# A change to a kernel

A Trainium2 kernel in raw Bass. Each change is traced through the code before it is run; then its result is given, and at the end why.

## The inputs

From the reference program:

~~~python
D_MODEL = 1024
BATCH = 1
SEQ = 256
DEPTH = 1
DEC_BATCH = 8
DEC_SEQ = 1
PAST_LEN = 1024
PAGE_SIZE = 128
SSM_EXPAND = 2
D_INNER = SSM_EXPAND * D_MODEL
SSM_HEAD_DIM = 64
SSM_HEADS = D_INNER // SSM_HEAD_DIM
SSM_GROUPS = 4
SSM_HEADS_PER_GROUP = SSM_HEADS // SSM_GROUPS
D_STATE = 128
CONV_WIDTH = 4
CONV_DIM = D_INNER + 2 * SSM_GROUPS * D_STATE
SSD_CHUNK = 128
ATTN_HEAD_DIM = 64
HEADS_PER_DIL_GROUP = 4
DIL_GROUPS = ((128, 1), (512, 4), (2048, 16))
N_ATTN_HEADS = HEADS_PER_DIL_GROUP * len(DIL_GROUPS)
ATTN_WIDTH = N_ATTN_HEADS * ATTN_HEAD_DIM
ATTN_OUT_WIDTH = HEADS_PER_DIL_GROUP * ATTN_HEAD_DIM
PROJ_SIZES = (D_INNER, CONV_DIM, SSM_HEADS, ATTN_WIDTH, ATTN_WIDTH, ATTN_WIDTH, D_MODEL, D_MODEL)
D_IN_PROJ = D_INNER + CONV_DIM + SSM_HEADS + 3 * ATTN_WIDTH + 2 * D_MODEL
N_EXPERTS = 32
TOP_K = 4
D_FF = D_MODEL
SWIGLU_LIMIT = 7.0
SWIGLU_ALPHA = 1.702
MOE_BLOCK = 128
ALPHA = (2.0 * DEPTH) ** 0.25
BETA = (8.0 * DEPTH) ** -0.25
~~~

The reference program's inputs, by name, type and shape:

~~~text
x_prompt: float32 [1, 256, 1024]
x_sample: float32 [8, 1, 1024]
state_ssm: float32 [1, 8, 32, 64, 128]
state_conv: float32 [1, 8, 3, 3072]
cache_kv_w128: float32 [1, 8, 128, 2, 4, 64]
cache_kv_w512: float32 [1, 8, 512, 2, 4, 64]
cache_kv_w2048: float32 [1, 8, 2048, 2, 4, 64]
w_in: float32 [1, 1024, 9504]
conv_w: float32 [1, 4, 3072]
conv_b: float32 [1, 3072]
dt_bias: float32 [1, 32]
a_log: float32 [1, 32]
d_skip: float32 [1, 32]
ssm_norm_g: float32 [1, 2048]
w_out_ssm: float32 [1, 2048, 1024]
w_out_attn: float32 [1, 256, 1024]
w_out: float32 [1, 1024, 1024]
ln1_g: float32 [1, 1024]
ln1_b: float32 [1, 1024]
w_router: float32 [1, 1024, 32]
b_router: float32 [1, 32]
w_gate_up: float32 [1, 32, 1024, 2048]
b_gate_up: float32 [1, 32, 2048]
w_down: float32 [1, 32, 1024, 1024]
b_down: float32 [1, 32, 1024]
ln2_g: float32 [1, 1024]
ln2_b: float32 [1, 1024]
~~~

## The kernel

This version passes the check below. Parts that the changes do not touch are left out, as marked.

~~~python
from contextlib import ExitStack
import numpy as np
import concourse.bass as bass
from concourse import mybir
F32 = mybir.dt.float32
F32R = mybir.dt.float32r
I32 = mybir.dt.int32
U32 = mybir.dt.uint32
ALU = mybir.AluOpType
ACT = mybir.ActivationFunctionType
X = mybir.AxisListType.X
P = 128
D = 1024
KT = D // P
TP, TS = 256, 8
T = TP + TS
# ... lines 17 to 20 left out
ZT, XT, QT, GT = 16, 24, 18, 16
# ... lines 22 to 24 left out
NT = 74
DT_COL = INNER + CONV_DIM
NH, DH, HG = 12, 64, 4
# ... lines 28 to 36 left out
BLK = 64
MAX_OV = 16
MAX_BLK = NE + MAX_OV
CH = 2048
RING = 5
HL = 4
N_PROJ = 37
N_SSM, N_ATT, N_OUT = 8, 1, 4
# ... lines 45 to 51 left out
NQ, QW = 4, 32
def bc(ap, shape):
    return ap.broadcast_to(shape)
def build(nc, x_prompt, x_sample, state_ssm, state_conv, cache_kv_w128, cache_kv_w512, cache_kv_w2048, w_in,
# ... lines 56 to 64 left out
    def S(name):
        if name not in sems:
            sems[name] = keep.enter_context(nc.semaphore(name))
        return sems[name]
    class Chain:
        def __init__(self, eng, name):
            self.eng, self.sem, self.n = eng, S(name), 0
        def then(self, ins):
            self.n = self.n + 1
            ins.then_inc(self.sem, 1)
            self.eng.wait_ge(self.sem, self.n)
    with keep:
# ... lines 77 to 79 left out
        bank = [psum[:, i, :] for i in range(8)]
# ... lines 81 to 92 left out
        def reached(name):
            s, names = next((s, names) for s, names in STAGES.items() if name in names)
            return S(s), names.index(name) + 1
# ... lines 96 to 104 left out
        with ExitStack() as raw:
            wlow = sb(raw, "wlow", [P, RING, CH], F32R)
        wnat = sb(keep, "wnat", [P, RING, CH])
# ... lines 108 to 117 left out
        def place(words, name, shape, dt=F32):
            with ExitStack() as spot:
                if words:
                    sb(spot, name + "_gap", [P, words])
                return sb(spot, name, shape, dt)
        SM, XB = 0, 912
        QK = XB + XT * T
        ZA = QK + QT * T
        SA = ZA + ZT * T
        XX = SA + 7680
# ... lines 128 to 140 left out
        gates = place(SA, "gates", [P, GT, T])
# ... lines 142 to 145 left out
        x_tok = place(ZA, "x_tok", [P, 3, D])
# ... lines 147 to 151 left out
        rows = place(SA, "rows", [29, CONV_DIM])
        dts = place(SA + 3072, "dts", [HEADS, 8, T])
        bgu_rows = place(SA + 5184, "bgu_rows", [P, 4, P])
        gn_rows = place(SA + 7232, "gn_rows", [ZT, P])
        ctmp = place(HA + 4096, "ctmp", [P, 3, 2, T])
        acb = place(SA, "acb", [P, 3, HPG, P])
        xdt = place(SA + 3072, "xdt", [P, 2, 512])
        xw = place(SA + 4096, "xw", [P, 2, 512])
        btok = place(SA + 5120, "btok", [P, 2, P])
        cbm = place(SA + 5376, "cbm", [P, 2, P])
        ctile = place(SA + 5632, "ctile", [P, HPG, P])
        s0 = place(SA + 6656, "s0", [P, 512])
        hT = place(SA + 7168, "hT", [P, 512])
# ... lines 165 to 177 left out
        rel = place(XB + 4992, "rel", [P, 3 * P])
        ast = place(XB + 5376, "ast", [P, 8, 2, NH])
        pT = place(XB + 5568, "pT", [P, 2, 3 * P])
        reli = relw[:, 0, :].bitcast(I32)
        relb = relw[:, 1, :].bitcast(I32)
        pa = place(HA + 4096, "pa", [P, NH, 3 * P])
        keys01 = place(HA, "keys01", [P, 2, TS, 256])
        vsel2 = place(HA, "vsel2", [P, TS, 256])
        qk = place(QK, "qk", [P, 2, 3, 256])
        pj = place(QK + 1536, "pj", [P, TS, 3, QW])
        sown = place(QK + 2304, "sown", [P, 2, 256])
        own_head = place(QK + 2816, "own_head", [P, NQ])
        own_token = place(QK + 2824, "own_token", [P, NQ])
        qkvs = place(SA + 4224, "qkvs", [TS, QT, P])
        qsplit = place(SA + 4224, "qsplit", [P, 768], F32R)
        oT = place(SA + 6528, "oT", [P, 2, T])
        sst = place(SA + 7056, "sst", [TS, 8, NH])
        stok = place(SA + 7152, "stok", [P, NH, TS])
        sback = place(SA + 7344, "sback", [TS, P])
        vsel1 = place(HA + 2048, "vsel1", [P, TS, 256])
        ss = place(QK + 2832, "ss", [TS, NH, P + 1])
# ... lines 199 to 204 stand in the diff
        wmx = place(XX, "wmx", [P, 2, CH])
        wmh = place(XX + 2 * CH, "wmh", [P, 4, CH])
        lns = place(XX + 6 * CH, "lns", [QW + TS, 2, 512])
        bdn = place(XX + 6 * CH, "bdn", [P, D])[BLK:BLK + NE, :]
        moe = ExitStack()
        xres = sb(moe, "xres", [P, 3, D])
        lnp = sb(moe, "lnp", [P, 2, D])
        fifth_a = sb(moe, "fifth_a", [P, CH])
        sb(moe, "moe_gap", [P, QK - 6144 - D])
        x1 = sb(moe, "x1", [P, 3, D])
        lg = sb(moe, "lg", [P, 3, NE])
        bw = sb(moe, "bw", [P, NE])
        mx = sb(moe, "mx", [P, 3, 8])
        ix = sb(moe, "ix", [P, 3, 8], U32)
        ixf = sb(moe, "ixf", [P, 3, 8])
        gate = sb(moe, "gate", [P, 3, TOPK])
        gsum = sb(moe, "gsum", [P, 3])
        with ExitStack() as behind:
            hu = sb(behind, "hu", [P, 2, KT * QW])
        with ExitStack() as behind:
            ysamp = sb(behind, "ysamp", [QW + TS, 512])
# ... lines 226 to 238 left out
        with ExitStack() as behind:
            gtok = sb(behind, "gtok", [P, TP])
# ... lines 241 to 265 left out
        part_cols = (slice(0, P), slice(P + TS, T), slice(P, P + TS))
        moe.close()
        hturn = place(0, "hturn", [P, 2 * 2 * KT * QW])
        hb = place(D, "hb", [P, 2 * 2 * KT * QW])
        orow_last = place(D, "orow_last", [P, 512])
        gtok_last = place(D + 512, "gtok_last", [P, TP])
        gsam_last = place(D + 512 + TP, "gsam_last", [P, BLK])
        sg = place(2 * D, "sg", [P, 2, KT * QW])
        hst = place(2 * D + 512, "hst", [P, KT, 2, QW])
# ... lines 275 to 280 left out
        def raw_ready(eng, n):
            eng.wait_ge(S(f"raw_landed{n % RING}"), 16 * (n // RING + 1))
        def native_slot(i):
            return (i + 2) % RING
        def native_ready(eng, i):
            eng.wait_ge(S(f"native_landed{native_slot(i)}"), 16 * (i // RING + 1))
        def half_of(ring, m):
            return ring[:, (m // 2) % RING, :].rearrange("p (k n) -> p k n", k=KT)[:, :, (m % 2) * P:(m % 2) * P + P]
# ... lines 289 to 300 left out
        a_scratch = nc.dram_tensor("a_scratch", (HEADS, TP), F32, kind="Internal").ap()
        x_scratch = nc.dram_tensor("x_scratch", (ZT, P, TS), F32, kind="Internal").ap()
        y_scratch = nc.dram_tensor("y_scratch", (ZT, P, TS), F32, kind="Internal").ap()
        def by_pool(m):
            return 30 <= m < 58
        def lows_before(m):
            return sum(by_pool(i) == by_pool(m) for i in range(m + 1))
        def ssm_part(ring, n):
            return ring[:, native_slot(n // 2), (n % 2) * (CH // 2):(n % 2 + 1) * (CH // 2)]
        def cached(gi, kv):
            w, d = DIL[gi]
            n = min(P, PAST // d)
            v = caches[gi][0].rearrange("b (j d) t h e -> j b d t (h e)", d=d)
            return n, v[P - n:P, :, 0, kv, :]
        SSM_SPLIT = (2, 3, 6, 7, 10, 11, 14, 15)
        def ssm_high(n):
            return (wsh[:, 0, :], wsh[:, 1, :], wsh2[:, :])[SSM_SPLIT.index(n) % 3]
        SPLIT_ACT = ("w2", "w3", "z2", "z3", "w6", "w7", "w10", "w11", "w14", "w15")
        SPLIT_DVE = ("z2", "w2", "z3", "w3", "w6", "w7", "w10", "w11", "w14", "w15")
        def high_ready(eng, what):
            eng.wait_ge(S("high_done"), NT + SPLIT_ACT.index(what) + 1)
        def low_ready(eng, what):
# ... lines 323 to 328 stand in the diff
        def in_halves(m):
            return m % PLACES in SPLIT_PLACES
        def moe_half(m, a_):
            if m % PLACES == SPLIT_PLACES[0]:
                return (fifth_a, fifth_b)[a_][:, :]
            if m % PLACES == SPLIT_PLACES[1]:
                return (wnat[:, 4, :], spare[:, 2, :])[a_]
            return moe_slot(m)[:, a_, :]
        def moe_sem(m):
            return S(f"moe_in{m % PLACES}")
        def moe_landed(eng, m, rep=0):
            parts = 2 if in_halves(m) else 1
            eng.wait_ge(moe_sem(m), 16 * parts * (m // PLACES + 1) + 16 * parts * rep)
        def first_chunk(b):
            return PAIR * b - 2
        def gate_up_done(eng, b):
            eng.wait_ge(S("chunk_used"), GU_CH if isinstance(b, int) and b == 0 else PAIR * b + 2)
        block = keep.enter_context(nc.Block())
        @block.sync
        def _(sp):
# ... lines 349 to 383 left out
            for u in range(N_PROJ):
# ... lines 385 to 418 left out
                elif u == 17:
                    with nc.allow_non_contiguous_dma(reason="eight tokens"):
                        sp.wait_ge(S("conv_done"), 12)
                        sp.dma_start(by_feature(x_scratch), xbc[:, X0:X0 + ZT, TP:T]).then_inc(S("xs_out"), 16)
# ... lines 423 to 435 left out
            def native(i):
# ... lines 437 to 440 left out
                dst = wnat[:, native_slot(i), :]
                if i < N_SSM:
                    pair, half = divmod(i, 2)
                    dst = dst.rearrange("p (k c) -> p k c", k=KT)
                    src = w_out_ssm[0, half * D:half * D + D, pair * 256:pair * 256 + 256].rearrange("(k p) c -> p k c", p=P)
                elif i == N_SSM:
                    dst = dst.rearrange("p (a c) -> p a c", a=2)
                    src = w_out_attn[0].rearrange("(a p) c -> p a c", p=P)
                else:
                    r = 256 * (i - N_SSM - N_ATT)
                    dst = dst.rearrange("p (a c) -> p a c", a=2)
                    src = w_out[0, r:r + 256, :].rearrange("(a p) c -> p a c", p=P)
                sp.dma_start(dst, src).then_inc(S(f"native_landed{native_slot(i)}"), 16)
# ... lines 454 to 459 left out
            for gi, (w, _) in enumerate(DIL):
                for kv in range(2):
# ... lines 462 to 465 left out
                    else:
                        sp.dma_start(prompt_kv[gi][0, 0, w - TP:w, kv].rearrange("(t p) h e -> p t (h e)", p=P),
# ... lines 468 to 470 left out
            for i in range(RING, N_SSM + N_ATT + N_OUT):
                native(i)
                move_cache(next(pieces))
                if i < N_SSM:
                    move_cache(next(pieces))
                elif i == N_SSM:
# ... lines 477 to 480 left out
            def gate_up(m, e, j):
                rows_ = wgu[bass.ds(e, 1), j * 256:(j + 1) * 256, :]
                if in_halves(m):
                    for a_ in range(2):
                        sp.dma_start(moe_half(m, a_), rows_.rearrange("e (p a) n -> p (e a) n", a=2)[:, a_, :]).then_inc(
                            moe_sem(m), 16)
                else:
                    sp.dma_start(moe_slot(m).rearrange("p a n -> p (a n)"), rows_.rearrange(
                        "e (p a) n -> p (e a n)", a=2)).then_inc(moe_sem(m), 16)
            def down(m, e, j):
                rows_ = wdn[bass.ds(e, 1), j * 512:(j + 1) * 512, :]
                if in_halves(m):
                    for a_ in range(2):
                        sp.dma_start(moe_half(m, a_).rearrange("p (a n) -> p a n", a=2), rows_.rearrange(
                            "e (p a) n -> p (e a) n", a=4)[:, 2 * a_:2 * a_ + 2, :]).then_inc(moe_sem(m), 16)
                else:
                    sp.dma_start(moe_slot(m).rearrange("p a n -> p (a n)"), rows_.rearrange(
# ... lines 498 to 500 left out
            for m in range(10):
                if m == 2:
                    for piece in pieces:
                        move_cache(piece)
                    sp.wait_ge(S("native_used"), N_SSM)
                elif m == 5:
                    sp.wait_ge(S("branch_b"), KT // 2)
                    sp.wait_ge(S("native_used"), N_SSM + 1)
                elif m == 6:
                    sp.wait_ge(S("native_used"), N_SSM + 3)
                elif m == 7:
                    sp.wait_ge(S("mix_psum"), 3)
# ... lines 513 to 545 left out
            for a_ in range(2):
                sp.dma_start(moe_half(m, a_).rearrange("p (a n) -> p a n", a=2), wdn[bass.ds(last, 1), 0:512, :].rearrange(
                    "e (p a) n -> p (e a) n", a=4)[:, 2 * a_:2 * a_ + 2, :]).then_inc(moe_sem(m + a_), 16)
            sp.wait_ge(S("chunk_used"), m + 2 - PLACES)
            quarter = moe_slot(m + 1).rearrange("p a (c n) -> p (a c) n", c=2)
            for i, c in enumerate((slice(0, 2), slice(2, 3), slice(3, 4))):
                sp.dma_start(quarter[:, c, :], wdn[bass.ds(last, 1), 512:1024, :].rearrange(
                    "e (p a) n -> p (e a) n", a=4)[:, c, :]).then_inc(S(f"moe_last{i}"), 16)
            for t in range(2):
                for half in range(2):
                    cols = slice(512 * half, 512 * half + 512)
                    sp.wait_ge(S("y_ready"), 2 * t + half + 1)
                    sp.dma_start(y_prompt[0, t * P:(t + 1) * P, cols], x1[:, t, cols]).then_inc(S("y_out"), 16)
            sp.wait_ge(S("y_out"), 64)
        @block.gpsimd
        def _(pool):
# ... lines 562 to 584 left out
            def low(m):
                if by_pool(m):
                    pool.wait_ge(S("high_done"), m + 1)
                    g.tensor_tensor(half_of(wlow, m), half_of(wraw, m), high_of(m).bitcast(F32),
                                    ALU.subtract).then_inc(S("low_pool"), 1)
# ... lines 590 to 624 left out
            for gi, (w, _) in enumerate(DIL):
                if w > TP:
                    dst = prompt_kv[gi][0, 0, 0:w - TP].rearrange("(p a) t h e -> p a (t h e)", p=P)
                    g.dma_start(dst, bc(zero[:, :].unsqueeze(1), [P, (w - TP) // P, 512])).then_inc(
                        S("zeros_out"), 16)
            pool.wait_ge(S("native_used"), N_SSM)
            g.memset(blkbase[:, :], 0.0).then_inc(S("pool_z"), 1)
            g.tensor_tensor(strict[:, :], later[:, :], ident[:, :], ALU.subtract).then_inc(S("ecol_ready"), 1)
# ... lines 633 to 645 left out
            def row_in_block(n, e):
                g.tensor_tensor(sl[:, :], slot[:, :, bass.ds(e, 1)].rearrange("p t e -> p (t e)"),
                                bc(blkbase[:, 0:1], [P, 3]), ALU.subtract).then_inc(S("sl_ready"), 1)
# ... lines 649 to 674 left out
        def _(act):
# ... lines 676 to 680 left out
            def high(m):
# ... lines 682 to 684 left out
                a.activation(high_of(m), half_of(wraw, m), ACT.Copy).then_inc(S("high_done"), 1)
            raw_ready(act, 0)
            a.activation(high_of(0)[:, 0:4, :], half_of(wraw, 0)[:, 0:4, :], ACT.Copy).then_inc(S("high_done"), 1)
# ... lines 688 to 697 left out
            def slot(m):
# ... lines 699 to 713 left out
                else:
                    a.activation(gates[:, m - G_AT, :], out, ACT.Sigmoid).then_inc(S("bank_free"), 1)
                if m + HL < NT:
# ... lines 717 to 720 left out
            for u in range(XT // 2):
# ... lines 722 to 729 left out
                if u == 1:
                    act.wait_ge(*reached("acum_ready"))
                    a.activation(dts[:, 4, 0:TP], dts[:, 4, 0:TP], ACT.Exp, scale=-1.0).then_inc(S("dt_exp"), 1)
                    a.activation(hcol[:, 4:5], acum[:, 1, P - 1:P], ACT.Exp).then_inc(S("dt_exp"), 1)
                    a.activation(dts[:, 7, 8:16], dts[:, 3, TP:T], ACT.Exp).then_inc(S("dt_exp"), 1)
# ... lines 735 to 836 left out
            def ssm_split(n):
                native_ready(act, n // 2)
                at = SSM_SPLIT.index(n)
# ... lines 840 to 843 left out
                a.activation(ssm_high(n), ssm_part(wnat, n), ACT.Copy).then_inc(S("high_done"), 1)
            def norm_split(gi):
                act.wait_ge(S("zz_ready"), gi + 1)
                a.activation(zhi[:, 4 * gi:4 * gi + 4, :], zz[:, 4 * gi:4 * gi + 4, :], ACT.Copy).then_inc(S("high_done"), 1)
# ... lines 848 to 901 left out
                    act.wait_ge(*reached("sarg_ready"))
                    a.activation(ss[:, :, :], ss[:, :, :], ACT.Exp).then_inc(stage("sexp_done"), 1)
            act.wait_ge(*reached("ssum_ready"))
            a.activation(sst[:, 3, :], sst[:, 2, :], ACT.Ln).then_inc(stage("sln_done"), 1)
            act.wait_ge(*reached("sdiff_ready"))
            a.activation(sst[:, 5, :], sst[:, 5, :], ACT.Exp).then_inc(stage("sw_done"), 1)
            act.wait_ge(*reached("pj_psum"))
            act.wait_ge(*reached("pj_clear"))
            for gi, (_, d) in enumerate(DIL):
                n = min(P, PAST // d)
                a.activation(pj[0:n, :, gi, 0:HG].rearrange("p b h -> p h b"),
                             bank[0][0:n, 32 * gi:32 * gi + 32].rearrange("p (h b) -> p h b", b=TS),
                             ACT.Copy).then_inc(S("pj_ready"), 1)
            act.wait_ge(S("oT_ready"), 3)
            act.wait_ge(S("kv_out"), 16 * 12)
            act.dma_start(xres[:, 0:2, :], x_prompt[0].rearrange("(t p) d -> p t d", p=P)).then_inc(S("xres_in"), 16)
            act.dma_start(xres[0:TS, 2, :], x_sample.rearrange("b s d -> (b s) d")).then_inc(S("xres_in"), 16)
            act.dma_start(lnp[:, 0, :], ln1_g.broadcast_to([P, D])).then_inc(S("xres_in"), 16)
            act.dma_start(lnp[:, 1, :], ln1_b.broadcast_to([P, D])).then_inc(S("xres_in"), 16)
            act.dma_start(bdn[:, :], b_down[0]).then_inc(S("router_in"), 16)
            def deviation(t, nth, r=None):
# ... lines 923 to 928 stand in the diff
            a.activation(x1T[2][:, :, :], bank[5][:, 0:KT * TS].rearrange("p (k i) -> p k i", k=KT), ACT.Copy).then_inc(
                S("x1T_ready"), 1)
            act.wait_ge(S("x1T_psum"), 2)
            a.activation(x1T[0][:, :, :], psum[:, 6:8, :].rearrange("p b (k i) -> p (b k) i", i=P), ACT.Copy).then_inc(
                S("x1T_ready"), 1)
            act.wait_ge(*reached("lpart0_psum"))
            a.activation(lpart[:, 0:P + TS], bank[4][:, 0:P + TS], ACT.Copy).then_inc(S("lpart_ready"), 1)
            deviation(1, 2)
            for half in range(2):
                act.wait_ge(S("x1T_psum"), 3 + half)
                a.activation(x1T[1][:, 4 * half:4 * half + 4, :], bank[half].rearrange("p (k i) -> p k i", i=P),
                             ACT.Copy).then_inc(S("x1T_ready"), 1)
            act.wait_ge(*reached("lpart1_psum"))
            a.activation(lpart[:, P + TS:T], bank[2][:, 0:P], ACT.Copy).then_inc(S("lpart_ready"), 1)
            act.wait_ge(*reached("gdiff_ready"))
            a.activation(gate[:, :, :], gate[:, :, :], ACT.Exp).then_inc(stage("gexp_done"), 1)
            act.wait_ge(S("x1_done"), 6)
            act.dma_start(lnp[:, 0, :], ln2_g.broadcast_to([P, D])).then_inc(S("ln2_in"), 16)
            act.dma_start(lnp[:, 1, :], ln2_b.broadcast_to([P, D])).then_inc(S("ln2_in"), 16)
            for i, row in enumerate((ln2_g, ln2_b)):
                for half, (at, n) in enumerate(((0, QW), (QW, TS))):
# ... lines 950 to 965 left out
            def gate_rows(b, at=2, tok=gtok, sam=gsam):
                act.wait_ge(S("gt_done"), b + 1)
                a.activation(tok[:, :], bank[at][:, 0:TP], ACT.Copy)
                a.activation(sam[0:BLK, 0:TS], bank[at][0:BLK, TP:T], ACT.Copy)
                a.activation(sam[BLK:P, QW:QW + TS], bank[at][BLK:P, TP:T], ACT.Copy).then_inc(S("gt_ready"), 1)
# ... lines 971 to 986 left out
            own.then(a.activation(st[:, 12:13], st[:, 0:1], ACT.Copy, scale=-1.0 / D))
            deviation(0, 3)
            own.then(a.activation(hturn[:, :], both, ACT.Square, bias=st[:, 12:13], accum_out=st[:, 1:2]))
            own.then(a.activation(st[:, 14:15], st[:, 1:2], ACT.Copy, scale=1.0 / D, bias=EPS))
# ... lines 991 to 1001 left out
        def _(dve):
            v = nc.vector
            own = Chain(dve, "dve_chain")
            for k in range(KT):
                dve.wait_ge(S("xh_done"), k + 1)
                v.tensor_tensor(xl[:, k, :], bank[(k + 4) % 8][:, 0:T], xh[:, k, :].bitcast(F32), ALU.subtract).then_inc(
                    S("xl_done"), 1)
            def low(m):
                if by_pool(m):
                    return
                dve.wait_ge(S("high_done"), m + 1)
                v.tensor_tensor(half_of(wlow, m), half_of(wraw, m), high_of(m).bitcast(F32), ALU.subtract).then_inc(
                    S("low_done"), 1)
            raw_ready(dve, 0)
            own.then(v.tensor_copy(high_of(0)[:, 4:8, :], half_of(wraw, 0)[:, 4:8, :]))
            dve.wait_ge(S("high_done"), 1)
            for ks in (slice(0, 4), slice(4, 8)):
                v.tensor_tensor(half_of(wlow, 0)[:, ks, :], half_of(wraw, 0)[:, ks, :],
                                high_of(0)[:, ks, :].bitcast(F32), ALU.subtract).then_inc(
                                    *((stage("low_half"), 1) if ks.start == 0 else (S("low_done"), 1)))
            low(1)
            dve.wait_ge(*reached("wdt_high"))
            v.tensor_tensor(wdt_l[:, :, :], wdt[:, :, :], wdt_h[:, :, :].bitcast(F32), ALU.subtract).then_inc(
# ... lines 1025 to 1046 left out
            for c in range(2):
                last = v.tensor_scalar(dts[:, 4, c * P:(c + 1) * P], acum[:, c, :], acum[:, c, P - 1:P], None,
                                       ALU.subtract)
            last.then_inc(stage("acum_ready"), 1)
            v.tensor_copy(dts[:, 7, 0:8], dts[:, 2, TP:T]).then_inc(S("dt_ready"), 1)
# ... lines 1052 to 1056 left out
            v.tensor_tensor(dts[:, 5, 0:TP], dts[:, 4, 0:TP], dts[:, 2, 0:TP], ALU.mult).then_inc(S("dt_ready"), 1)
            v.tensor_scalar(dts[:, 6, 0:HEADS], ident[0:HEADS, 0:HEADS], hcol[:, 4:5], None, ALU.mult).then_inc(
                S("dt_ready"), 1)
            def convolve(u):
# ... lines 1061 to 1063 left out
                for m in range(1, CW):
                    for k in range(2):
                        t = ctmp[:, u % 3, k, :]
                        last = v.scalar_tensor_tensor(out=t[:, m:TP], in0=xbc[:, 2 * u + k, 0:TP - m],
                                                      scalar=cs[:, f + k, 3 - m:4 - m], in1=t[:, m:TP], op0=ALU.mult,
# ... lines 1069 to 1071 left out
                t = ctmp[:, u % 3, :, TP:T]
# ... lines 1073 to 1086 left out
            xs_ = xbc[:, X0:X0 + ZT, TP:T]
# ... lines 1088 to 1090 left out
            def ssd_prepare(it):
                gi, c = divmod(it, 2)
                heads = slice(gi * HPG, (gi + 1) * HPG)
# ... lines 1094 to 1109 left out
            def ssd_finish(it):
                gi, c = divmod(it, 2)
                cols = slice(c * P, (c + 1) * P)
# ... lines 1113 to 1116 left out
                for f in range(4):
                    x = xbc[:, X0 + 4 * gi + f, cols]
# ... lines 1119 to 1175 left out
            for i in range(ZT // 2):
                if i == 4:
# ... lines 1178 to 1180 left out
                    v.tensor_tensor(zz[:, :, TP:T], zz[:, :, TP:T], xs_, ALU.mult).then_inc(S("yz_ready"), 1)
                if i in (2, 5):
                    low(64 + i // 5)
                z = zz[:, 2 * i:2 * i + 2, 0:TP]
                last = v.tensor_tensor(z, z, xbc[:, X0 + 2 * i:X0 + 2 * i + 2, 0:TP], ALU.mult)
# ... lines 1186 to 1191 left out
            def mask_of(gi):
# ... lines 1193 to 1200 left out
                own.then(v.scalar_tensor_tensor(out=mk, in0=mk, scalar=NEG, in1=rel[:, :], op0=ALU.mult,
                                                op1=ALU.subtract))
# ... lines 1203 to 1222 left out
            def norm_low(gi):
                high_ready(dve, f"z{gi}")
                v.tensor_tensor(zlo[:, 4 * gi:4 * gi + 4, :], zz[:, 4 * gi:4 * gi + 4, :],
                                zhi[:, 4 * gi:4 * gi + 4, :].bitcast(F32), ALU.subtract).then_inc(S("low_done"), 1)
            def ssm_low(n):
                high_ready(dve, f"w{n}")
                v.tensor_tensor(ssm_part(wlow, n), ssm_part(wnat, n), ssm_high(n).bitcast(F32),
                                ALU.subtract).then_inc(S("low_done"), 1)
            def gated_a(pair):
                dve.wait_ge(S("native_used"), 2 * pair + 2)
                if pair == 0:
                    dve.wait_ge(S("bank_free"), NT)
                ga = gates[:, 2 * pair:2 * pair + 2, :]
                v.tensor_tensor(ga, psum[:, 6:8, 0:T], ga, ALU.mult).then_inc(S("a_read"), 1)
            for h in range(NH):
                if h == 6:
                    dve.wait_ge(*reached("qhi_done"))
                    v.tensor_tensor(qsplit[BLK + QW:BLK + QW + TS, :],
                                    psum[0:TS, 0:2, :].rearrange("p b c -> p (b c)")[:, 0:768],
                                    qsplit[BLK:BLK + TS, :].bitcast(F32), ALU.subtract).then_inc(stage("qlo_ready"), 1)
# ... lines 1243 to 1258 left out
            def merge_weights(st, peak, add, ready):
# ... lines 1260 to 1266 left out
                for gi in range(3):
                    last = v.tensor_tensor(st(5, gi), lse[gi], st(4, 0), ALU.subtract)
# ... lines 1269 to 1302 left out
            merge_weights(ast_of, 1, ALU.subtract, ("aln_done", "adiff_ready", "aw_done"))
# ... lines 1304 to 1331 left out
            v.tensor_tensor(ss[:, :, :], ss[:, :, :], bc(sst[:, 0, :].unsqueeze(2), [TS, NH, P + 1]),
                            ALU.subtract).then_inc(stage("sarg_ready"), 1)
# ... lines 1334 to 1354 left out
            v.tensor_tensor(sown[:, :, :].rearrange("p r (h e) -> p r h e", e=DH),
                            bank[5].rearrange("p (r h e) -> p r h e", r=2, e=DH),
                            bc(own_head[:, :].unsqueeze(1).unsqueeze(3), [P, 2, HG, DH]), ALU.mult).then_inc(
                stage("sown_ready"), 1)
            dve.wait_ge(*reached("so_psum"))
            v.tensor_copy(oT[:, :, TP:T], bank[4][:, 0:2 * TS].rearrange("p (f b) -> p f b", b=TS)).then_inc(
                S("oT_ready"), 1)
            gated_a(3)
            for pair in range(KT // 2):
                dve.wait_ge(S("branch_b"), pair + 1)
                if pair == 0:
                    dve.wait_ge(S("router_w"), 48)
                    v.tensor_tensor(bw[:, :], bank[0][:, 288:288 + NE], br[:, :], ALU.add).then_inc(stage("bw_ready"), 1)
                gb = gates[:, KT + 2 * pair:KT + 2 * pair + 2, :]
                own.then(v.tensor_tensor(gb, psum[:, 2 * pair:2 * pair + 2, 0:T], gb, ALU.mult))
                dve.wait_ge(S("a_read"), pair + 1)
                ga = gates[:, 2 * pair:2 * pair + 2, :]
                v.tensor_tensor(ga, ga, gb, ALU.add).then_inc(S("merge_done"), 1)
            def statistics(t, nth):
                r = P if t < 2 else TS
# ... lines 1375 to 1380 stand in the diff
            own.then(v.memset(ixf[:], -1.0))
            v.memset(mx[:], 0.0)
            v.memset(cnt[:, 3, :], 1.0)
            own.then(v.memset(gsum[:], 1.0))
            own.then(v.tensor_reduce(fold[:, :], ident[:, :].rearrange("p (q e) -> p e q", e=NE), X, ALU.add))
            dve.wait_ge(S("xres_in"), 64)
            dve.wait_ge(S("ecol_ready"), 7)
            dve.wait_ge(*reached("bw_ready"))
            def centred(nth, t):
                r = P if t < 2 else TS
                st = lnst[0:r, t, :]
                dve.wait_ge(S("mix_psum"), nth + 1)
                if t == 2:
                    for q in range(NQ):
                        cols = slice(256 * q, 256 * q + 256)
                        last = v.scalar_tensor_tensor(out=x1[0:r, t, cols], in0=xres[0:r, t, cols], scalar=ALPHA,
                                                      in1=bank[4][QW * q:QW * q + TS, 0:256], op0=ALU.mult, op1=ALU.add)
                    own.then(last)
                for half in range(2):
                    cols = slice(512 * half, 512 * half + 512)
                    if t < 2:
                        own.then(v.scalar_tensor_tensor(out=x1[0:r, t, cols], in0=xres[0:r, t, cols], scalar=ALPHA,
                                                        in1=bank[2 * t + half], op0=ALU.mult, op1=ALU.add))
                    last = v.bn_stats(st[:, 6 * half:6 * half + 6], x1[0:r, t, cols])
                own.then(last)
                statistics(t, nth)
                for half in range(2):
                    cols = slice(512 * half, 512 * half + 512)
                    xs_ = x1[0:r, t, cols]
                    v.scalar_tensor_tensor(out=xs_, in0=xs_, scalar=st[:, 12:13], in1=lnp[0:r, 0, cols],
                                           op0=ALU.subtract, op1=ALU.mult).then_inc(S("x1_rows"), 1)
# ... lines 1412 to 1416 left out
            def normed(t, turned):
                r = P if t < 2 else TS
                for half in range(2):
                    dve.wait_ge(S("x1T_psum"), turned + half if t == 1 else turned)
                    cols = slice(512 * half, 512 * half + 512)
                    xs_ = x1[0:r, t, cols]
                    v.scalar_tensor_tensor(out=xs_, in0=xs_, scalar=lnst[0:r, t, 14:15], in1=lnp[0:r, 1, cols],
                                           op0=ALU.mult, op1=ALU.add).then_inc(S("x1_done"), 1)
            logits = (bank[5][:, P:P + NE], bank[3][:, 0:NE], bank[5][0:TS, P + NE:P + 2 * NE])
            def top(t):
                r = P if t < 2 else TS
                own.then(v.scalar_tensor_tensor(out=lg[0:r, t, :], in0=logits[t], scalar=lnst[0:r, t, 14:15],
                                                in1=bw[0:r, :], op0=ALU.mult, op1=ALU.add))
                own.then(v.max(mx[0:r, t, :], lg[0:r, t, :]))
                own.then(v.max_index(ix[0:r, t, :], mx[0:r, t, :], lg[0:r, t, :]))
                own.then(v.tensor_copy(ixf[0:r, t, :], ix[0:r, t, :]))
            def chosen(lo, hi):
                n = hi - lo
                own.then(v.tensor_tensor(pick[:, lo:hi, :, :], bc(ecol[:, :].unsqueeze(1).unsqueeze(1), [P, n, TOPK, NE]),
                                         bc(ixf[:, lo:hi, 0:TOPK].unsqueeze(3), [P, n, TOPK, NE]), ALU.is_equal))
                v.tensor_reduce(mask[:, lo:hi, :], pick[:, lo:hi, :, :].rearrange("p t j e -> p t e j"), X,
                                ALU.add).then_inc(S("mask_made"), 1)
            def less_top(t):
                r = P if t < 2 else TS
                return v.tensor_scalar(gate[0:r, t, :], mx[0:r, t, 0:TOPK], mx[0:r, t, 0:1], None, ALU.subtract)
            rank, total = bank[6][:, 0:3 * NE].rearrange("p (t e) -> p t e", e=NE), bank[7][:, 0:NE]
            def row_numbers(lo, hi):
                own.then(v.scalar_tensor_tensor(out=sl0[:, lo:hi, :], in0=rank[:, lo:hi, 0:2], scalar=1.0,
                                                in1=mask[:, lo:hi, 0:2], op0=ALU.add, op1=ALU.mult))
# ... lines 1446 to 1451 stand in the diff
            one_over(1, 0)
            normed(2, 1)
            normed(0, 2)
            dve.wait_ge(*reached("logits0_psum"))
            top(0)
            chosen(0, 1)
            centred(2, 1)
            one_over(2, 1)
            top(2)
            dve.wait_ge(S("consts_ready"), 2)
            dve.wait_ge(*reached("rank0_psum"))
            dve.wait_ge(S("mask_made"), 1)
            row_numbers(0, 1)
            first_one_hot(0, oneh, 0, 1).then_inc(stage("oneh_first"), 1)
            normed(1, 3)
            dve.wait_ge(*reached("logits1_psum"))
            top(1)
            chosen(1, 3)
            less_top(0)
            less_top(1)
            less_top(2).then_inc(stage("gdiff_ready"), 1)
# ... lines 1473 to 1485 left out
            own.then(v.tensor_tensor(delta, incl, over_, ALU.subtract))
# ... lines 1487 to 1578 left out
            def less_mean(t, op):
                for half in range(2):
                    cols = slice(512 * half, 512 * half + 512)
                    last = v.scalar_tensor_tensor(out=x1[:, t, cols], in0=bank[3 + 2 * t + half], scalar=lnst[:, t, 12:13],
                                                  in1=lnp[:, 0, cols], op0=op, op1=ALU.mult)
                return last
            def last_rows(t):
                for half in range(2):
                    cols = slice(512 * half, 512 * half + 512)
                    v.scalar_tensor_tensor(out=x1[:, t, cols], in0=x1[:, t, cols], scalar=lnst[:, t, 14:15],
                                           in1=lnp[:, 1, cols], op0=ALU.mult, op1=ALU.add).then_inc(S("y_ready"), 1)
# ... lines 1590 to 1594 left out
            own.then(less_mean(0, ALU.subtract))
# ... lines 1596 to 1607 left out
            own.then(v.scalar_tensor_tensor(out=ysamp[:, :], in0=bank[7][0:both, :], scalar=st[:, 12:13], in1=lns[:, 0, :],
                                            op0=ALU.subtract, op1=ALU.mult))
# ... lines 1610 to 1613 left out
        def _(pe):
# ... lines 1615 to 1630 left out
            def project(m):
# ... lines 1632 to 1634 left out
                if m:
                    pe.wait_ge(S("low_pool" if by_pool(m) else "low_done"), lows_before(m))
                else:
                    pe.wait_ge(*reached("low_half"))
                hi, lo = high_of(m), half_of(wlow, m)
                for k in range(KT):
                    if m == 0 and k == 4:
                        pe.wait_ge(S("low_done"), 1)
                    mm(out, hi[:, k, :], xh[:, k, :], start=(k == 0), stop=False)
                    mm(out, hi[:, k, :], xl[:, k, :], start=False, stop=False)
                    last = mm(out, lo[:, k, :], xh[:, k, :], start=False, stop=(k == KT - 1))
# ... lines 1646 to 1667 left out
            for a_, k in enumerate((2, 3, 5)):
                for c in range(2):
                    src = acum[:, c, :] if k == 3 else dts[:, k, c * P:(c + 1) * P]
                    o = (2 * a_ + c) * HEADS
# ... lines 1672 to 1679 left out
            def ssd_prepare(it):
                gi, c = divmod(it, 2)
                cols = slice(c * P, (c + 1) * P)
# ... lines 1683 to 1689 left out
                for f in range(4):
                    tr(bank[0][:, f * P:(f + 1) * P], xbc[:, X0 + 4 * gi + f, cols], ident[:, :])
                tr(bank[1][:, 0:P], xbc[:, B0 + gi, cols], ident[:, :])
                mm(bank[1][:, P:2 * P], xbc[:, B0 + gi, cols], xbc[:, C0 + gi, cols], start=True, stop=True).then_inc(
# ... lines 1694 to 1724 left out
            def bc_spread(b):
# ... lines 1726 to 1729 left out
                for gi in range(GROUPS):
                    rows_ = slice(QW * gi, QW * gi + QW)
                    one = QW * gi + QW - TS + b
                    last = mm(bank[2 + b % 2][rows_, 0:2 * P], bc(ident[rows_, one:one + 1], [QW, QW]), bcrow[rows_, :],
# ... lines 1734 to 1784 left out
            for gi in range(GROUPS):
                rows_ = slice(QW * gi, QW * gi + QW)
                last = mm(bank[gi][:, 0:T], bc(ident[rows_, QW * gi:QW * gi + 1], [QW, P]), rstd[rows_, :], start=True,
# ... lines 1788 to 1790 left out
            def sample_turns():
                pe.wait_ge(S("zz_ready"), GROUPS)
                for f in range(QT):
                    if f < 16:
                        last = tr(bank[f // 4][0:TS, (f % 4) * P:(f % 4 + 1) * P], qkv[:, f, TP:T], ident[:, :])
                    else:
                        last = mm(bank[0][QW:QW + TS, (f - 16) * P:(f - 15) * P], qkv[:, f, TP:T], ident[:, :],
                                  start=True, stop=True)
                last.then_inc(stage("qkvs_psum"), 1)
            def scores(h):
                if h >= 2:
                    pe.wait_ge(S("score_read"), h - 1)
                rows_ = slice(DH * (h % 2), DH * (h % 2) + DH)
                q, k = qkv[rows_, Q0 + h // 2, :], qkv[rows_, K0 + h // 2, :]
# ... lines 1805 to 1807 left out
            def from_ssm(n):
                pair, r = divmod(n, 4)
                if n == 0:
                    pe.wait_ge(S("bank_free"), NT)
                if r == 0 and pair:
                    pe.wait_ge(S("a_read"), pair)
                if n in SSM_SPLIT:
                    low_ready(pe, f"w{n}")
                    hi, lo = (w.rearrange("p (k n) -> p k n", k=4) for w in (ssm_high(n), ssm_part(wlow, n)))
                else:
                    native_ready(pe, n // 2)
                    w = ssm_part(wnat, n).rearrange("p (k n) -> p k n", k=4)
                for odd in range(2):
                    out, cols = bank[6 + odd][:, 0:T], slice(odd * P, (odd + 1) * P)
                    for k in range(4):
                        f = 4 * r + k
                        if n not in SSM_SPLIT:
                            last = mm(out, w[:, k, cols], zz[:, f, :], start=(f == 0), stop=False)
                            continue
                        mm(out, hi[:, k, cols], zhi[:, f, :], start=(f == 0), stop=False)
                        mm(out, hi[:, k, cols], zlo[:, f, :], start=False, stop=False)
                        last = mm(out, lo[:, k, cols], zhi[:, f, :], start=False, stop=(f == ZT - 1))
# ... lines 1830 to 1842 left out
            def weights_times_v(m):
                hg, gi = divmod(m, 3)
                pe.wait_ge(S("pT_ready"), m + 1)
                rows_ = slice(DH * (hg % 2), DH * (hg % 2) + DH)
                cols = slice((hg // 2) * P, (hg // 2) * P + P)
                vcol = slice((hg % 2) * DH, (hg % 2) * DH + DH)
                vt = kvtok[:, :, 6 + 2 * gi + hg // 2, vcol]
                mm(bank[2][rows_, cols], vt[:, 0, :], pT[:, m % 2, 0:P], start=(gi == 0), stop=(gi == 2))
                mm(bank[3][rows_, cols], vt[:, 0, :], pT[:, m % 2, P:2 * P], start=(gi == 0), stop=False)
                mm(bank[3][rows_, cols], vt[:, 1, :], pT[:, m % 2, 2 * P:3 * P], start=False,
                   stop=(gi == 2)).then_inc(S("pv_done"), 1)
            def query_spread(b):
# ... lines 1855 to 1859 left out
                rows_ = slice(BLK, BLK + QW + TS)
                one = bc(own_rows2[rows_, b:b + 1], [QW + TS, P])
                q = qsplit[rows_, :]
# ... lines 1863 to 1920 left out
            for f in range(2):
                mm(bank[4][:, TS * f:TS * f + TS], selfo[:, f * P:(f + 1) * P], ident[0:TS, 0:TS], start=True, stop=False)
                for r in range(2):
                    last = mm(bank[4][:, TS * f + NQ * r:TS * f + NQ * r + NQ], sown[:, r, f * P:(f + 1) * P],
                              own_token[:, :], start=False, stop=(r == 1))
            last.then_inc(stage("so_psum"), 1)
            def native_rows(i):
                native_ready(pe, i)
                return wnat[:, native_slot(i), :].rearrange("p (a n) -> p a n", a=2)
            from_ssm(15)
            pe.wait_ge(S("router_w"), 48)
            for k in range(KT):
                mm(bank[0][:, 288:288 + NE], bc(lncol[:, k:k + 1], [P, P]), wr[:, k, :], start=(k == 0), stop=(k == KT - 1))
            pe.wait_ge(S("oT_ready"), 3)
            w = native_rows(N_SSM)
            for m in range(KT):
                if m == 6:
                    pe.wait_ge(S("a_read"), 4)
                for a_ in range(2):
                    last = mm(bank[m][:, 0:T], w[:, a_, m * P:(m + 1) * P], oT[:, a_, :], start=(a_ == 0),
                              stop=(a_ == 1))
# ... lines 1942 to 1951 stand in the diff
            for a_ in range(2):
                mix_rows(0, 0, a_)
            pe.wait_ge(S("merge_done"), KT // 2)
            for k in range(KT):
                for q in range(NQ):
                    last = mm(bank[4][QW * q:QW * q + TS, 0:256], gates[:, k, TP:T], w[k // 2][:, k % 2, 256 * q:256 * q + 256],
                              start=(k == 0), stop=(k == KT - 1))
            last.then_inc(S("mix_psum"), 1)
            def turn_rows(t, ks):
                r = P if t < 2 else TS
                for k in ks:
                    at = (bank[6 + k // 4][:, (k % 4) * P:(k % 4 + 1) * P], bank[k // 4][:, (k % 4) * P:(k % 4 + 1) * P],
                          bank[5][:, TS * k:TS * k + TS])[t]
                    last = tr(at, x1[0:r, t, k * P:(k + 1) * P], ident[0:r, 0:r])
                last.then_inc(S("x1T_psum"), 1)
            def logits_part(t, i):
                at = bank[2] if t == 1 else bank[4]
                cols = slice(0, P) if t == 1 else part_cols[t]
                for q in range(NQ):
                    last = mm(at[QW * q:QW * q + QW, cols], wr[:, 4 * i + q, :], x1T[t][:, 4 * i + q, :], start=(i == 0),
                              stop=(i == 1))
# ... lines 1973 to 1992 left out
            for t in range(2):
                for j in range(N_OUT):
                    for a_ in range(2):
                        if t == 1 and j == 3 and a_ == 1:
# ... lines 1997 to 1999 left out
                        if t or j:
                            last = mix_rows(t, j, a_)
                    if j == N_OUT - 1:
                        last.then_inc(S("mix_psum"), 1)
# ... lines 2004 to 2041 left out
            def experts_bias():
# ... lines 2043 to 2047 left out
                for half in range(2):
                    mm(bank[7][QW * half:QW * half + TS, :], gmT[:, TP:T], bdn[:, 512 * half:512 * half + 512],
# ... lines 2050 to 2058 left out
            def gather(n, rows_=oneh, at=0):
                pe.wait_ge(S("oneh_ready"), n + 1)
                for h in range(2):
                    for t in range(3):
                        for q in range(NQ):
                            last = mm(bank[at][q * QW:(q + 1) * QW, 256 * h:256 * h + 256], rows_[:, t, h * QW:(h + 1) * QW],
                                      of_quarter(t, q), start=(t == 0), stop=(t == 2))
                last.then_inc(S("gath_done"), 1)
            def gate_up(b, m0, rep, js=range(GU_CH), x_rows=xst, at=0):
                pe.wait_ge(S("xst_ready"), b + 1)
                for j in js:
                    moe_landed(pe, m0 + j, rep)
                    for a_ in range(2):
                        w = moe_half(m0 + j, a_).rearrange("p (u j q c) -> p q u j c", u=2, j=2, q=NQ)
                        k = 2 * j + a_
# ... lines 2074 to 2078 left out
            def down(b, m0, rep, js=range(DN_CH), at=2, final=False):
                pe.wait_ge(S("hst_ready"), b + 1)
                rows_ = hst_last if final else hst
                if at == 2:
                    pe.wait_ge(S("gt_ready"), b + 1)
                for j in js:
# ... lines 2085 to 2087 left out
                    for c in range(4):
# ... lines 2089 to 2094 left out
                        for half in range(2):
                            col = (c % 2) * D + 512 * half
                            last = mm(bank[at][BLK * half:BLK * half + BLK, :], rows_[:, k, :, :].rearrange("p h r -> p (h r)"),
# ... lines 2098 to 2106 left out
            def combine(b, final, first=False):
# ... lines 2108 to 2111 left out
                for t in range(2):
                    for half in range(2):
                        rows_ = slice(BLK * half, BLK * half + BLK)
                        last = mm(bank[3 + 2 * t + half], tok[rows_, t * P:(t + 1) * P], out[rows_, :], start=first,
# ... lines 2116 to 2157 left out
            def blocks(lo, hi):
                with pe.Fori(lo, hi) as n:
# ... lines 2160 to 2178 left out
_OUTS = ([(1, TP, D), (TS, 1, D), (1, 1, HEADS, HP, NST), (1, 1, CW - 1, CONV_DIM)]
# ... lines 2180 to 2196 left out
~~~

## The check

Each version is built for the chip and then run in the instruction-level simulator with its race detector on. The run must end, and the outputs must be finite and agree with the reference within bounds. A version can fail by a data race, a semaphore race, a deadlock, NaN or inf, wrong values, a read of memory that it has not written, or a refusal by the build. The simulator fills memory that was never written with NaN and refuses most reads of bytes that still belong to an earlier tile.

## Change 1, to the kernel above

~~~diff
--- before.py
+++ after.py
@@ -199,6 +199,9 @@
         zhi = place(XX - 128, "zhi", [P, ZT, T], F32R)
         zlo = place(ZA, "zlo", [P, ZT, T], F32R)
         selfo = place(SM, "selfo", [TS, NH * DH])
+        mix_hi = place(SA + 2112, "mix_hi", [P, 4, D], F32R)
+        gates_hi = place(SA + 6272, "gates_hi", [P, KT // 2, TP], F32R)
+        gates_lo = place(SA + (KT // 2) * T, "gates_lo", [P, KT // 2, T], F32R)
         keys_of = (keys01[:, 0], keys01[:, 1], keys2[:, :, :])
         vsel = (vsel0[:, :, :], vsel1[:, :, :], vsel2[:, :, :])
         own_rows = ident[:, :].rearrange("p (q r) -> p q r", r=QW)
@@ -323,6 +326,16 @@
             eng.wait_ge(S("low_done"), lows_before(NT - 1) + SPLIT_DVE.index(what) + 1)
         def ssm_used(eng, n):
             eng.wait_ge(S("native_used" if n % 2 else "half_used"), n // 2 + 1)
+        MIX_ACT = ("w4", "w5", "g4", "w6", "g6", "w7")
+        MIX_DVE = ("g4", "g6", "w4", "w5", "w6", "w7")
+        def mix_high_ready(eng, what):
+            eng.wait_ge(S("high_done"), NT + len(SPLIT_ACT) + MIX_ACT.index(what) + 1)
+        def mix_low_ready(eng, what):
+            eng.wait_ge(S("low_done"), lows_before(NT - 1) + len(SPLIT_DVE) + MIX_DVE.index(what) + 1)
+        def mix_part(ring, k):
+            return ring[:, native_slot(N_SSM + N_ATT + k // 2), (k % 2) * D:(k % 2 + 1) * D]
+        def mix_high(k):
+            return mix_hi[:, (3, 2, 0, 1)[k - 4], :]
         def moe_slot(m):
             return (wmh[:, 0:2, :], wmh[:, 2:4, :], whm[:, 0:2, :], wmx[:, :, :], None, wnat[:, 0:2, :], wnat[:, 2:4, :],
                     spare[:, 0:2, :], None)[m % PLACES]
@@ -923,6 +936,21 @@
                 r = r or (P if t < 2 else TS)
                 act.wait_ge(S("var_ready"), nth + 2)
                 a.activation(lnst[0:r, t, 14:15], lnst[0:r, t, 14:15], ACT.Sqrt).then_inc(S("std_done"), 1)
+            def mix_split(k):
+                native_ready(act, N_SSM + N_ATT + k // 2)
+                if k > 5:
+                    act.wait_ge(S("merge_done"), 2 * (k - 5))
+                a.activation(mix_high(k), mix_part(wnat, k), ACT.Copy).then_inc(S("high_done"), 1)
+            def gates_split(k):
+                act.wait_ge(S("merge_done"), k // 2 + 1)
+                act.wait_ge(S("branch_b"), KT // 2)
+                a.activation(gates_hi[:, k - 4:k - 2, :], gates[:, k:k + 2, 0:TP], ACT.Copy).then_inc(S("high_done"), 1)
+            mix_split(4)
+            mix_split(5)
+            gates_split(4)
+            mix_split(6)
+            gates_split(6)
+            mix_split(7)
             deviation(2, 0)
             deviation(0, 1)
             act.wait_ge(S("x1T_psum"), 1)
@@ -1375,6 +1403,16 @@
                 st = lnst[0:r, t, :]
                 own.then(v.bn_aggr(st[:, 12:14], st[:, 0:12]))
                 v.tensor_scalar(st[:, 14:15], st[:, 13:14], EPS, None, ALU.add).then_inc(S("var_ready"), 1)
+            def mix_low(k):
+                mix_high_ready(dve, f"w{k}")
+                v.tensor_tensor(mix_part(wlow, k), mix_part(wnat, k), mix_high(k).bitcast(F32),
+                                ALU.subtract).then_inc(S("low_done"), 1)
+            def gates_low(k):
+                mix_high_ready(dve, f"g{k}")
+                v.tensor_tensor(gates_lo[:, k - 4:k - 2, 0:TP], gates[:, k:k + 2, 0:TP],
+                                gates_hi[:, k - 4:k - 2, :].bitcast(F32), ALU.subtract).then_inc(S("low_done"), 1)
+            gates_low(4)
+            gates_low(6)
             for z in (x1[:, 2, :], lg[:], gate[:], pick[:], mask[:]):
                 last = v.memset(z, 0.0)
             own.then(last)
@@ -1446,6 +1484,9 @@
             def first_one_hot(n, at, lo, hi):
                 return v.tensor_tensor(at[:, lo:hi, :], bc(iota64[:, :].unsqueeze(1), [P, hi - lo, BLK]),
                                        bc(sl0[:, lo:hi, n:n + 1], [P, hi - lo, BLK]), ALU.is_equal)
+            dve.wait_ge(S("mix_psum"), 1)
+            for k in range(4, KT):
+                mix_low(k)
             centred(0, 2)
             centred(1, 0)
             one_over(0, 2)
@@ -1942,10 +1983,19 @@
                 if m % 2:
                     last.then_inc(S("branch_b"), 1)
             def mix_rows(t, j, a_):
+                k = 2 * j + a_
+                rows_ = slice(t * P, t * P + P)
+                if t == 0 and k >= 4:
+                    mix_low_ready(pe, f"w{k}")
                 for half in range(2):
-                    last = mm(bank[2 * t + half], gates[:, 2 * j + a_, t * P:t * P + P],
-                              w[j][:, a_, 512 * half:512 * half + 512], start=(j == 0 and a_ == 0),
-                              stop=(j == N_OUT - 1 and a_ == 1))
+                    out, cols = bank[2 * t + half], slice(512 * half, 512 * half + 512)
+                    if k < 4:
+                        last = mm(out, gates[:, k, rows_], w[j][:, a_, cols], start=(k == 0), stop=False)
+                        continue
+                    hi, lo = mix_high(k)[:, cols], mix_part(wlow, k)[:, cols]
+                    mm(out, gates_hi[:, k - 4, rows_], hi, start=False, stop=False)
+                    mm(out, gates_lo[:, k - 4, rows_], hi, start=False, stop=False)
+                    last = mm(out, gates_hi[:, k - 4, rows_], lo, start=False, stop=(k == KT - 1))
                 return last
             w = [native_rows(N_SSM + N_ATT + j) for j in range(N_OUT)]
             pe.wait_ge(S("merge_done"), 1)
~~~

### Trace

1. The hunks in order.
- Placements: `mix_hi` at SA+2112 (4 x 1024 words), `gates_hi` at SA+6272 (4 x 256), `gates_lo` at SA+1056 (4 x 264).
- Helpers: positions counted on `high_done` and `low_done`, `mix_part` over `wnat`/`wlow`, and `mix_high(k)`, which maps k=4,5,6,7 to slots 3,2,0,1.
- ScalarE: six copies (`mix_split`, `gates_split`) before `deviation(2, 0)`, each with one `high_done` increment.
- VectorE: `gates_low(4)`, `gates_low(6)` before the memsets.
- VectorE: a wait on `mix_psum` 1 and four `mix_low` before `centred(0, 2)`.
- TensorE: `mix_rows` with three products for k>=4 into banks 0 to 3.

2. Addresses, in words relative to SA. `gates` holds 16 x 264 = 4224 words, 0 to 4224. Feature tile g starts at 264g, so tile 15 is 3960 to 4224. `gates_lo` is 1056 to 2112, exactly tiles 4 to 7. `mix_hi` slot 0 is 2112 to 3136, slot 1 is 3136 to 4160, slot 2 is 4160 to 5184, and slot 3 is 5184 to 6208. `gates_hi` is 6272 to 7296, below 7680. `oT` is 6528 to 7056, `qkvs` is 4224 to 6528, and `qsplit` is 4224 to 4992.

3. Is the count on `high_done` right? MIX_ACT is w4, w5, g4, w6, g6, w7, and the ScalarE calls come in that order after the earlier NT + 10. For w4 the wait is NT+11, for w7 NT+16. ScalarE issues all of these, so each value has one meaning. `low_done`: MIX_DVE is g4, g6, w4, w5, w6, w7, and VectorE issues the gates pair, then k=4 to 7. These agree.

4. `gates_split(4)` writes `gates_hi[0:2]`, words 6272 to 6784, over part of `oT`. The branch-B products read `oT`. The line `act.wait_ge(S("branch_b"), KT // 2)` waits for 4, incremented by the matmul of m=7, and matmuls complete in program order, so all reads of `oT` are over. It also waits for `merge_done` 3, so tiles 4 and 5 (pair 2) are final. For k=6, `merge_done` 4 covers tiles 6 and 7. This closes.

5. `gates_low(k)` subtracts in place: output word equals input word for tiles k, k+1, columns 0 to 255. The wait on `g4` or `g6` puts it after the ScalarE read. The sample products read `gates[:, k, TP:T]`, columns 256 to 263, which it leaves alone. `mix_rows(0, 0, a_)` takes tiles 0 and 1, outside `gates_lo`. All operands are in SBUF and fp32 size. Both close.

6. `mix_split(4)` copies native piece 9 + 2 = 11, slot (11+2)%5 = 3, into `mix_hi` slot 3, words 5184 to 6208. That overlays `qkvs` on 8 partitions. ScalarE has passed `act.wait_ge(S("oT_ready"), 3)`, incremented after `so_psum`, the end of the printed sample-attention chain. No later printed reader of `qkvs` appears.

7. `mix_split(6)` writes slot 0, words 2112 to 3136, which lie in tiles 8 to 11 (11 ends at 3168). Those are the `gb` of pairs 0 and 1, since `gb = gates[:, KT + 2 * pair:KT + 2 * pair + 2, :]`. The wait is `merge_done` 2*(6-5) = 2, which covers both. `mix_split(7)` writes slot 1, 3136 to 4160, tiles 11 to 15, and waits for `merge_done` 4. Both are ordered.

8. `mix_split(5)` writes slot 2, words 4160 to 5184. Does it stay clear of `gates`? Tile 15 ends at 4224, so words 4160 to 4224 are shared: `gates[:, 15, 200:264]`, on all 128 partitions. Tile 15 is the second half of `gb` for pair 3. The guard is `if k > 5:`, so k=5 takes no `merge_done` wait. It has only `native_ready(act, 11)` and what ScalarE passed earlier.

9. Could those earlier waits order it after pair 3? VectorE runs pair 3 after `dve.wait_ge(S("branch_b"), pair + 1)`, that is 4. It then does `psum[:, 6:8, 0:T]` times `gb` into `gb`, and adds `gb` to `ga`. TensorE reaches `branch_b` 4 only after `from_ssm(15)`, the router-bias products, its own wait on `oT_ready` 3, and 16 matmuls. ScalarE waits on the same `oT_ready` 3, then `kv_out`, issues five DMAs, then runs `mix_split(4)` and `mix_split(5)`. `kv_out` counts cache rows sent out and depends on no merge. The first ScalarE wait on `branch_b` is in `gates_split(4)`, one instruction later than the write.

10. Could the landing of piece 11 carry the order? It reuses the slot of piece 6, which serves `from_ssm(12)` and `(13)`. The waits inside `native` are left out. The SP code issues all pieces up to 12 before its first printed wait on `branch_b`. TensorE also needs piece 12 for its mixing products. Nothing printed makes piece 11 follow `merge_done` 4.

11. What follows: the ScalarE copy of weights can overwrite the sigmoid gates of tile 15, columns 200 to 263, before VectorE multiplies them. Or VectorE's product can land on top of `mix_high(5)[:, 0:64]`. That is write against read and write against write across two engines, which are independent streams ordered only by semaphores. If ScalarE comes first, tokens 200 to 263 of feature tile 7 would also be wrong.

12. The remaining places. `mix_low(k)` rewrites `mix_part(wlow, k)` from `mix_part(wnat, k)`. Its matching use in `ssm_low` suggests `wlow` and `wnat` share slots, though the lines placing them are partly left out. The sample products read unsplit weights; `dve.wait_ge(S("mix_psum"), 1)` sits after them, so that order holds. k=0 to 3 are not split, so `mix_rows(0, 0, a_)` is unaffected.

13. Is there a cycle? VectorE waits for `mix_psum` 1, which needs only `merge_done` 4, issued by VectorE earlier. ScalarE's `mix_split(7)` needs `merge_done` 4 too. TensorE waits for the new `low_done` counts only in `mix_rows` with t=0, k>=4, which the printed order puts after the sample products. For t=1 it relies on the same waits already passed. No cycle shows.

14. Accumulation: k=0 starts with `start=(k == 0)`, k=7 ends with `stop`, and the three terms hi·hi, lo·hi, hi·lo fill the same bank columns. No fault there.

15. Weighing: the one open fault is the 64-word overlap between slot 2 of `mix_hi` and tile 15 of `gates`, with no wait on `merge_done` before `mix_split(5)`. A race detector should see it on any schedule, since no semaphore joins the two. Wrong values would be a consequence and come later. The forecast is a data race in SBUF between ScalarE's copy and VectorE's merge of pair 3.

Verdict before the run: it fails with a data race (chance of passing: 6 in 100).

### Result

The version read memory that it had not written, or went out of bounds.

~~~text
RuntimeError: Attempt to read data for sbuf tensor gates (id: 44) accessed memory that's potentially conflicting with
  - mix_hi (line 78, 
~~~

## Trying a fix

Steps 8 to 11 found it: the message's `gates` is tile 15, still to be read by the merge of pair 3, and its `mix_hi` is slot 2, written by `mix_split(5)` without a `merge_done` wait. The message is cut after "line 78".

~~~diff
--- before.py
+++ after.py
@@ -939,6 +939,6 @@
             def mix_split(k):
                 native_ready(act, N_SSM + N_ATT + k // 2)
-                if k > 5:
-                    act.wait_ge(S("merge_done"), 2 * (k - 5))
+                if k > 4:
+                    act.wait_ge(S("merge_done"), KT // 2)
                 a.activation(mix_high(k), mix_part(wnat, k), ACT.Copy).then_inc(S("high_done"), 1)
             def gates_split(k):
~~~

The copy into slot 2 now starts only after `merge_done` 4, hence after the last read and write of tiles 14 and 15; the later slots keep at least their old order. No cycle arises: the merges need `branch_b`, which waits for no ScalarE work after `oT_ready`, and no address or count moves. The remaining risk is a second fault that the refusal hid, such as an overlay with a placement in the left-out lines. Chance of passing: 85 in 100.

The patched version passed the check.

The run confirms that the wait before `mix_split(5)` is enough in the simulator; the patched version was not run on a chip. It cures the fault, with addresses and counts unchanged. It also orders more than the overlap asks: `gates_split(4)`, which needs `merge_done` 3, now stands behind 4. The wait of k=6, raised from 2 to 4, adds nothing behind k=5. That `branch_b` needs no later ScalarE work rests partly on left-out lines.

## Why change 1 failed

The rule that stopped the run is the checker's own: it refuses most reads of bytes that another tile has taken. On a chip no printed wait orders the copy and the merge either (not run). The Trainium skill's architecture page says engines run in parallel and are ordered only by semaphores, so sigmoid gates could be replaced by weights.

The trace in hindsight. Steps 8 to 11 reached the cause, and the patched version bears it out. The wrong part is the class, in step 15: "A race detector should see it on any schedule". That assumed the race detector would report the overlap first.

`mix_hi` and `gates` are two named tensors placed on the same bytes. The check as stated "refuses most reads of bytes that still belong to an earlier tile", and here a read through one name after a write through the other met an ownership check of that kind. Step 9 supplied the order: ScalarE needs only its earlier waits and piece 11, while VectorE needs 16 more matmuls behind the same `oT_ready` 3, so the overwrite likely comes before the read. Together these pointed to a refused read of `gates` before the run.

Step 13 is too narrow where it says that `mix_psum` 1 "needs only `merge_done` 4": `w` calls `native_rows` for all four pieces, so the sample products also need pieces 9 to 12 to have landed. Nothing printed turns that into a cycle.

To carry over. When a new buffer is laid over a live one, compute the start and the end of every slot against the live tiles, and check that the write of each slot that reaches one is ordered after that tile's last read and write, by a wait or an explicit drain, its own or an earlier one. If the two have different names, expect that the simulator may report a read of another tensor's bytes before it reports a race.
